# A change to a kernel

A Trainium2 kernel in Tile for eight cores. Each change is traced through the code before it is run; then its result is given, and at the end why.

## The inputs

From the reference program:

~~~python
D_MODEL = 1024
BATCH = 1
SEQ = 1024
DEPTH = 1
N_BRANCHES = 4
MIX_W = D_MODEL // 4
N_GROUPS = 4
GROUP_W = MIX_W // N_GROUPS
POOL_WINDOWS = (2, 4, 8, 16)
SHORT_CONV_K = 3
CONFORMER_CONV_K = 31
CHUNK = 128
COL_POOL = 0
COL_SCONV = MIX_W
COL_CONF = 4 * MIX_W
COL_GMLP = 6 * MIX_W
COL_GATE = 8 * MIX_W
IN_COLS = COL_GATE + N_BRANCHES * D_MODEL
MEM_LEN = 256
N_XA_HEADS = 4
XA_HEAD_DIM = D_MODEL // N_XA_HEADS
N_EXPERTS = 16
N_EXPERT_GROUPS = 4
EXPERTS_PER_GROUP = N_EXPERTS // N_EXPERT_GROUPS
GROUP_SCORE_TOPK = 2
TOP_K = 2
D_EXPERT = D_MODEL // 4
ALPHA = (2 * DEPTH) ** 0.25
BETA = (8 * DEPTH) ** -0.25
LN_EPS = 1e-5
kernel_name = 'hybrid_gated_pool_conv_gmlp_xattn_grouped_moe'
~~~

The reference program's inputs, by name, type and shape, before any split over the cores:

~~~text
x: bfloat16 [1, 1024, 1024]
mem: bfloat16 [1, 256, 1024]
w_in: bfloat16 [1, 1024, 6144]
b_gate: bfloat16 [1, 4096]
pool_w: bfloat16 [1, 4, 64, 64]
pool_scale: bfloat16 [1, 256]
sc_conv_w: bfloat16 [1, 3, 256]
cf_conv_w: bfloat16 [1, 31, 256]
cf_ln_g: bfloat16 [1, 256]
cf_ln_b: bfloat16 [1, 256]
gm_ln_g: bfloat16 [1, 256]
gm_ln_b: bfloat16 [1, 256]
gm_ws: bfloat16 [1, 4, 128, 128]
gm_bs: bfloat16 [1, 4, 128]
w_branch: bfloat16 [1, 4, 256, 1024]
w_out: bfloat16 [1, 1024, 1024]
ln1_g: bfloat16 [1, 1024]
ln1_b: bfloat16 [1, 1024]
xa_wq: bfloat16 [1, 1024, 1024]
xa_wkv: bfloat16 [1, 1024, 2048]
xa_wo: bfloat16 [1, 1024, 1024]
ln2_g: bfloat16 [1, 1024]
ln2_b: bfloat16 [1, 1024]
router_w: bfloat16 [1024, 16]
router_b: bfloat16 [16]
moe_w_gu: bfloat16 [1, 16, 1024, 512]
moe_w_down: bfloat16 [1, 16, 256, 1024]
ln3_g: bfloat16 [1, 1024]
ln3_b: bfloat16 [1, 1024]
~~~

## The kernel

This version passes the check below. Parts that the changes do not touch are left out, as marked.

~~~python
import numpy as np
from contextlib import ExitStack
import concourse.bass as bass
from concourse import mybir
from concourse.libnrt import PhysicalAddress, get_dma_mask_from_physical, logical_to_physical_core_id
from concourse.kernels.custom_comms.operand import DstId, remote_transfer
from concourse.replica_groups import get_hbm_peer
F32 = mybir.dt.float32
BF16 = mybir.dt.bfloat16
ACT = mybir.ActivationFunctionType
ALU = mybir.AluOpType
AX = mybir.AxisListType
POOL = mybir.EngineType.Pool
NCORES = 8
TOK = 128
D = 1024
HALO = 32
TH = TOK + HALO
TP = TH + TOK
NE = 16
CAP = 48
EPS = 1e-5
ALPHA = 2.0 ** 0.25
A2 = 2.0 * ALPHA
GROUPS = [list(range(8))]
def input_shard_spec():
    return {}
def _tables():
# ... lines 29 to 41 left out
    iota = np.tile(np.arange(CAP, dtype=np.float32) - 128.0, (128, 1))
    low = np.tile(np.tril(np.ones((4, 4), np.float32), -1).reshape(1, 16), (128, 1))
    ident = np.eye(128, dtype=np.float32)
# ... lines 45 to 48 left out
def _phys(lg, slot):
    return logical_to_physical_core_id(lg, slot, trn_type="TRN2")
def kernel(tc, ins, outs):
    nc = tc.nc
    out = outs[0]
    V = nc.vector
# ... lines 55 to 59 left out
    def wview(ap):
        return ap.rearrange("(k p) n -> p k n", p=128)
    def after(dma, dep):
        tc.add_manual_dep(dma.ins, dep.ins.name,
                          mybir.DependencyInfo(mybir.DependencyClass.Sync, mybir.DependencyReason.DATA),
                          reason="load order")
    def pair_send(cc, sem, dst, src):
        for arm in tc.SwitchCoreId([POOL], n=128):
            peer = get_hbm_peer(arm.pa)
            cc.remote_dma_fused([remote_transfer(dst_ids=[DstId(rid=peer.peer_routing_id, pnc=peer.peer_pid)],
                                                 dma_engine_mask=peer.peer_dma_mask, remote_sem=sem.sem, src=src, dst=dst)])
        cc.wait_inc(sem, 16, acquire=[dst])
# ... lines 72 to 83 left out
    ):
        def pst(shape, dt=F32):
            return ps.tile(shape, dt, tag="ps", name="ps")
        def pe_warm(n):
            p_ = pst([128, 512])
            for _ in range(n):
                nc.tensor.matmul(p_[:], lhsT=ident, rhs=cst[:, 0:512], start=True, stop=True)
        def pbk(n=512):
            return psb.tile([128, n], F32, tag="pb", name="pb")
        early = ExitStack()
        ep = early.enter_context(tc.sbuf_pool(name="early", bufs=1))
        es = early.enter_context(tc.sbuf_pool(name="esm", bufs=2))
        xo = ap.tile([128, D], BF16, name="xo")
        xh = ep.tile([HALO, D], BF16, name="xh")
        xp = ep.tile([128, D], BF16, name="xp")
        per = cp.tile([128, 35], F32, name="per")
        cst = cp.tile([128, 528 + CAP], BF16, name="cst")
        vr1 = cp.tile([68, 128], BF16, name="vr1")
        bgr = cp.tile([16, 128], BF16, name="bgr")
        vr2 = cp.tile([10, 128], BF16, name="vr2")
        vr3 = cp.tile([32, 128], BF16, name="vr3")
        ident, idhi, idlo, tri, iota = (cst[:, 0:128], cst[:, 128:256], cst[:, 256:384], cst[:, 384:512],
                                        cst[:, 512:512 + CAP])
        low = cst[:, 512 + CAP:528 + CAP]
        ws_in = cp.tile([128, 4, 128], BF16, name="ws_in")
        pw_in = cp.tile([128, 2, 64], BF16, name="pw_in")
        gmrow = cp.tile([1, 512], BF16, name="gmrow")
        memt = ep.tile([128, 2, D], BF16, name="memt")
        wk = ep.tile([128, 8, 128], BF16, name="wk")
        wv = ep.tile([128, 8, 128], BF16, name="wv")
        kvw = wview(ins["xa_wkv"][0])
        wout = wp.tile([128, 8, D], BF16, name="wout", tag="wout")
        wq = wp.tile([128, 8, D], BF16, name="wq", tag="wq")
        kv = ap.tile([128, 8, 512], BF16, name="kv")
        brP = ap.tile([128, 4, 2, 128], BF16, name="brP")
        mgR = ap.tile([128, 4, 128], BF16, name="mgR")
        l1b = cp.tile([128, 2, D], BF16, name="l1b")
        wbr = ep.tile([128, 4, 2, 512], BF16, name="wbr")
        def v128(ap_):
            return ap_.rearrange("(r c) -> r c", c=128)
        def load_in(c0, parts=1):
            t = ep.tile([128, 8, 512], BF16, name="w%d" % c0, tag="w%d" % c0)
            n = 8 // parts
            for q in range(parts):
                nc.sync.dma_start(out=t[:, q * n:q * n + n, :], in_=w_in[:, q * n:q * n + n, c0:c0 + 512])
            return t
        def load_gate(b, dep=None):
            t = ep.tile([128, 8, 512], BF16, name="wg%d" % b, tag=("wg0", "wg1", "w1024", "w1536")[b])
            d = nc.sync.dma_start(out=t[:], in_=w_in[:, :, bass.ds(half * 512 + (2048 + b * 1024), 512)])
            if dep is not None:
                after(d, dep)
            return t
        vpos = {"cf": 0, "sc": 62, "bg": 68, "cf_ln_g": 0, "cf_ln_b": 2, "pool_scale": 4, "gm_bs": 6,
                "ln1_g": 10, "ln1_b": 18, "ln2_g": 26, "ln2_b": 34}
        def vcol(nm, i):
            return vc2[:, vpos[nm] + i:vpos[nm] + i + 1]
        def scw(i):
            return vc1[:, 62 + i:63 + i]
        def rstd_of(mv, eps):
            ve = sp.tile([128, 1], F32, tag="ve", name="ve")
            V.tensor_scalar(ve[:], mv[:, 1:2], eps, None, ALU.add)
            rs = sp.tile([128, 1], F32, tag="rs", name="rs")
            nc.gpsimd.tensor_tensor(rs[:], ve[:], mhalf[:], ALU.pow)
            return rs
# ... lines 148 to 174 left out
        ones1 = cp.tile([1, 128], BF16, name="ones1")
        V.memset(ones1[:], 1.0)
        mhalf = cp.tile([128, 1], F32, name="mhalf")
        V.memset(mhalf[:], -0.5)
        bd = cp.tile([128, 2, 128], BF16, name="bd")
        V.memset(bd[:], 0.0)
        warm = cp.tile([1, 1], F32, name="warm")
        nc.scalar.activation(warm[:], mhalf[0:1, :], ACT.Gelu_apprx_tanh)
        vps = pst([128, 68], BF16)
        nc.tensor.transpose(vps[:], vr1[0:68, :], ident[:68, :68])
        cfb = cp.tile([128, 62], BF16, name="cfb")
        nc.scalar.copy(cfb[:], vps[:, 0:62])
        vc1 = cp.tile([128, 68], F32, name="vc1")
        V.tensor_copy(vc1[:], vps[:])
        xT = ap.tile([128, 8, TP], BF16, name="xT")
        V.tensor_scalar(xh[:], xh[:], per[:HALO, 34:35], None, ALU.mult)
        for k in range(0, 8, 4):
            p1 = pst([128, 4, TH], BF16)
            for j in range(4):
                nc.tensor.transpose(p1[:, j, HALO:TH], xo[:, bass.ts(k + j, 128)], ident)
            for j in range(4):
                nc.tensor.transpose(p1[:, j, 0:HALO], xh[:, bass.ts(k + j, 128)], ident[:HALO, :HALO])
            if k:
                nc.scalar.copy(xT[:, k:k + 4, 0:TH], p1[:])
            else:
                V.tensor_copy(xT[:, k:k + 4, 0:TH], p1[:])
        diag = ep.tile([128, 62, 128], BF16, name="diag")
        nc.gpsimd.tensor_tensor(diag[:, 36:62, :], ident.rearrange("p (o c) -> p o c", o=1).to_broadcast([128, 26, 128]),
                                cfb[:, 36:62].rearrange("p (k o) -> p k o", o=1).to_broadcast([128, 26, 128]), ALU.mult)
        for k in range(24):
            V.tensor_scalar(diag[:, k, :], ident, vc1[:, k:k + 1], None, ALU.mult)
        cc = cca.enter_context(tc.collective(replica_groups=GROUPS, shared_outs=[kv[:], brP[:], mgR[:]], sems=3))
        s_kv, s_br, s_mg = cc.sems
        last_mm = [None]
        def proj2(wt, c, n=TH):
            p_ = pst([128, 2, n])
            for h in range(2):
                for k in range(8):
                    last_mm[0] = nc.tensor.matmul(p_[:, h, :], lhsT=wt[:, k, c + h * 128:c + h * 128 + 128],
                                                  rhs=xT[:, k, TH - n:TH], start=k == 0, stop=k == 7)
            return p_
        pb = proj2(w_cf, 256)
        pa = proj2(w_cf, 0)
        th = ep.tile([128, 2, TH], F32, name="th")
        nc.scalar.activation(th[:], pb[:], ACT.Tanh, scale=0.5)
        z = ep.tile([128, 2, TH], BF16, name="z")
        V.scalar_tensor_tensor(z[:], th[:], 1.0, pa[:], ALU.add, ALU.mult)
        for k in range(24, 36):
            V.tensor_scalar(diag[:, k, :], ident, vc1[:, k:k + 1], None, ALU.mult)
        puv = pst([128, 512])
        for k in range(8):
            nc.tensor.matmul(puv[:], lhsT=xT[:, k, HALO:TH], rhs=w_gm[:, k, :], start=k == 0, stop=k == 7)
        uv = ep.tile([128, 512], F32, name="uv")
        nc.scalar.activation(uv[:], puv[:], ACT.Gelu_apprx_tanh)
        st2 = sp.tile([128, 6], F32, tag="st", name="st")
        mv2 = sp.tile([128, 2], F32, tag="mv", name="mv")
        V.bn_stats(st2[:], uv[:, 256:512])
        V.bn_aggr(mv2[:], st2[:])
        rs2 = rstd_of(mv2, EPS)
        pcv = pst([128, 256])
        for h in range(2):
            for k in range(31):
                nc.tensor.matmul(pcv[:, h * 128:(h + 1) * 128], lhsT=z[:, h, 2 + k:2 + k + 128],
                                 rhs=diag[:, k * 2 + h, :], start=k == 0, stop=k == 30)
        pgb = pst([128, 512])
        nc.tensor.matmul(pgb[:], lhsT=ones1[:], rhs=gmrow[:], start=True, stop=True)
        gmb = ep.tile([128, 512], F32, name="gmb")
        nc.scalar.copy(gmb[:], pgb[:])
        wsm = ep.tile([128, 4, 128], BF16, name="wsm")
        wsT = ep.tile([128, 4, 128], BF16, name="wsT")
        nc.gpsimd.affine_select(wsm[:], ws_in[:], pattern=[[0, 4], [-1, 128]], compare_op=ALU.is_ge, fill=0.0,
                                base=0, channel_multiplier=1)
        pw = pst([128, 4, 128], BF16)
# ... lines 248 to 252 left out
        vc2 = cp.tile([128, 42], F32, name="vc2")
        V.tensor_copy(vc2[:, 0:10], vps2[:])
        halfv = cp.tile([128, 4], F32, name="halfv")
# ... lines 256 to 258 left out
        hbg = cp.tile([128, 16], F32, name="hbg")
        V.tensor_scalar(hbg[:], vps3[:], 0.5, None, ALU.mult)
        vn = ep.tile([128, 256], F32, name="vn")
        vb = ep.tile([128, 256], BF16, name="vb")
# ... lines 263 to 267 left out
        after(nc.sync.dma_start(out=wk[:], in_=kvw[:, :, bass.ds(pid * 128, 128)]), got_s2)
        after(nc.sync.dma_start(out=wv[:], in_=kvw[:, :, bass.ds(pid * 128 + 1024, 128)]), got_s2)
        wgt.append(load_gate(1, got_s2))
        for nm in ("ln1_g", "ln1_b", "ln2_g", "ln2_b"):
            o = vpos[nm] - 10
            after(nc.sync.dma_start(out=vr3[o:o + 8, :], in_=v128(ins[nm][0])), got_s2)
        cg = ep.tile([128, 2, TH], F32, name="cg")
        nc.scalar.copy(cg[:], pcg[:])
        pp_ = pst([128, 8, 128], BF16)
        for k in range(8):
            nc.tensor.transpose(pp_[:, k, :], xp[:, bass.ts(k, 128)], ident)
        nc.scalar.copy(xT[:, :, TH:TP], pp_[:])
        brT = ep.tile([128, 4, 2, 128], BF16, name="brT")
        st = sp.tile([128, 6], F32, tag="st", name="st")
        mv = sp.tile([128, 2], F32, tag="mv", name="mv")
        V.bn_stats(st[:], pcv[:])
        V.bn_aggr(mv[:], st[:])
        rs = rstd_of(mv, 4.0 * EPS)
        cn = ep.tile([128, 256], BF16, name="cn")
        V.tensor_scalar(cn[:], pcv[:], mv[:, 0:1], rs[:], ALU.subtract, ALU.mult)
        pbg = proj2(w_s2, 0, 128)
        bg = ep.tile([128, 2, 128], F32, name="bg")
        nc.scalar.copy(bg[:], pbg[:])
        psv = pst([128, 256])
        for g in range(4):
            nc.tensor.matmul(psv[:, g * 64:(g + 1) * 64], lhsT=wsT[:, g, :], rhs=vb[:, g * 64:(g + 1) * 64],
                             start=True, stop=True)
        dt_ = ep.tile([128, 256], BF16, name="dt_")
        for g in range(4):
            s_ = slice(g * 64, (g + 1) * 64)
            V.scalar_tensor_tensor(dt_[:, s_], psv[:, s_], vcol("gm_bs", g), uv[:, s_], ALU.add, ALU.mult)
        pct = pst([128, 2, 128], BF16)
        for h in range(2):
            nc.tensor.transpose(pct[:, h, :], cn[:, h * 128:(h + 1) * 128], ident)
        for h in range(2):
            yh = es.tile([128, 128], F32, tag="yh", name="yh")
            tn = es.tile([128, 128], F32, tag="tn", name="tn")
            nc.scalar.activation(tn[:], pct[:, h, :], ACT.Tanh, scale=halfv[:, h:h + 1], bias=halfv[:, 2 + h:3 + h])
            V.tensor_scalar(yh[:], pct[:, h, :], halfv[:, h:h + 1], halfv[:, 2 + h:3 + h], ALU.mult, ALU.add)
            V.scalar_tensor_tensor(brT[:, 2, h, :], tn[:], 1.0, yh[:], ALU.add, ALU.mult)
        pxs = proj2(w_s1, 256)
        pz = proj2(w_s1, 0)
        wgt.append(load_gate(2, last_mm[0]))
        pdt = pst([128, 2, 128], BF16)
        for h in range(2):
            nc.tensor.transpose(pdt[:, h, :], dt_[:, h * 128:(h + 1) * 128], ident)
        cx = ep.tile([128, 2, TH], F32, name="cx")
        V.tensor_tensor(cx[:], cg[:], pxs[:], ALU.mult)
        zp = ep.tile([128, 2, TH], F32, name="zp")
# ... lines 317 to 321 left out
        acc = ep.tile([128, 2, 128], F32, name="acc")
# ... lines 323 to 327 left out
        s2 = ep.tile([128, 2, TH], F32, name="s2")
        s4 = ep.tile([128, 2, TH], F32, name="s4")
        s8 = ep.tile([128, TH], F32, name="s8")
        S = ep.tile([128, 2, 128], F32, name="S")
        pl = ep.tile([128, 2, 128], BF16, name="pl")
# ... lines 333 to 341 left out
        pa_ = pst([128, 2, 128])
# ... lines 343 to 345 left out
        def gate(b, mid=None):
            wg = wgt[b]
            gt = ep.tile([128, 4, 256], F32, name="gt%d" % b)
            gts.append(gt)
            for jj in range(0, 4, 2):
                pg = pst([128, 2, 256])
                for j in range(2):
                    c = (jj + j) * 128
                    for k in range(8):
                        mm = nc.tensor.matmul(pg[:, j, :], lhsT=wg[:, k, c:c + 128], rhs=xT[:, k, HALO:TP],
                                              start=k == 0, stop=k == 7)
                for j in range(2):
                    i = b * 4 + jj + j
                    nc.scalar.activation(gt[:, jj + j, :], pg[:, j, :], ACT.Tanh, scale=0.5, bias=hbg[:, i:i + 1])
                if mid is not None and jj == 0:
                    mid()
            return mm
        macc = [ep.tile([128, 4, 128], F32, name="macc%d" % s) for s in range(2)]
        mgO = ap.tile([128, 4, 128], BF16, name="mgO")
        mgP = ap.tile([128, 4, 128], BF16, name="mgP")
        def term(b, s, j0=0, nj=4):
# ... lines 367 to 374 left out
            if b == 0:
                V.scalar_tensor_tensor(macc[s][:, js], gsl, 1.0, pt[:], ALU.add, ALU.mult)
            else:
                tm = es.tile([128, 4, 128], F32, tag="tm", name="tm")
                V.scalar_tensor_tensor(tm[:, 0:nj], gsl, 1.0, pt[:], ALU.add, ALU.mult)
                if b < 3:
                    nc.gpsimd.tensor_tensor(macc[s][:, js], macc[s][:, js], tm[:, 0:nj], ALU.add)
                else:
                    V.tensor_tensor(mg[:, js], macc[s][:, js], tm[:, 0:nj], ALU.add)
        g0 = gate(0)
        for h in range(2):
            nc.tensor.matmul(pa_[:, h, :], lhsT=bd[:, h, :], rhs=pl[:, h, :], start=True, stop=True)
            nc.scalar.activation(brT[:, 0, h, :], pa_[:, h, :], ACT.Identity, scale=vcol("pool_scale", h))
        pair_send(cc, s_br, brP[:], brT[:])
        for b in range(4):
            after(nc.sync.dma_start(out=wbr[:, b], in_=ins["w_branch"][0][b].rearrange("(k p) n -> p k n", p=128)[:, :, bass.ds(half * 512, 512)]), g0)
        wgt.append(load_gate(3, g0))
        memT = ep.tile([128, 8, 256], BF16, name="memT")
        for a in range(2):
# ... lines 394 to 398 left out
        kvs = ep.tile([128, 512], BF16, name="kvs")
# ... lines 400 to 409 left out
        cc.wait_inc(s_kv, 16, acquire=[kv[:]])
# ... lines 411 to 416 left out
        after(nc.sync.dma_start(out=wout[:, 0:4, :], in_=wov[:, bass.ds(half * 4, 4), :]), g1)
        after(nc.sync.dma_start(out=wout[:, 4:8, :], in_=wov[:, bass.ds(((pid + 1) % 2) * 4, 4), :]), g1)
        term(0, 0)
        g2 = gate(2)
        after(nc.sync.dma_start(out=wq[:, :, 0:512], in_=wqv[:, :, 0:512]), g2)
# ... lines 422 to 424 left out
        def mid3():
            term(2, 1)
            term(2, 0)
            term(3, 1, 0, 2)
            term(3, 0, 0, 2)
        gate(3, mid3)
        warm2 = cp.tile([1, 1], F32, name="warm2")
# ... lines 432 to 446 left out
        after(nc.sync.dma_start(out=wq[:, :, 512:1024], in_=wqv[:, :, 512:1024]), own_mg)
# ... lines 448 to 453 left out
        lp = ctx.enter_context(tc.sbuf_pool(name="late", bufs=1, reuse_waits="tile"))
        wo = lp.tile([128, 8, D], BF16, name="wo", tag="wo")
        wgu = lp.tile([128, 2, 8, 512], BF16, name="wgu")
        wdn = lp.tile([128, 2, 2, D], BF16, name="wdn")
        rw = lp.tile([128, 8, NE], BF16, name="rw")
        rb = lp.tile([1, NE], BF16, name="rb")
        l2b = lp.tile([128, 2, D], BF16, name="l2b")
        l3b = lp.tile([128, 2, D], BF16, name="l3b")
# ... lines 462 to 475 left out
        def ln_stats(pb_, eps):
            st = sp.tile([128, 2, 6], F32, tag="lst", name="lst")
            for n in range(2):
                V.bn_stats(st[:, n, :], pb_[n][:])
            mv = sp.tile([128, 2], F32, tag="mv", name="mv")
            V.bn_aggr(mv[:], st[:].rearrange("p a b -> p (a b)"))
            rs = rstd_of(mv, eps)
            nb = sp.tile([128, 1], F32, tag="nb", name="nb")
            V.scalar_tensor_tensor(nb[:], mv[:, 0:1], -1.0, rs[:], ALU.mult, ALU.mult)
            return mv, rs, nb
        def norm_act(o, pb_, n, ln):
            sl = slice(n * 512, (n + 1) * 512)
            nc.scalar.activation(o[:, sl], pb_[n][:], ACT.Identity, scale=ln[1][:], bias=ln[2][:])
        def norm_dve(o, pb_, n, ln):
            sl = slice(n * 512, (n + 1) * 512)
            V.tensor_scalar(o[:, sl], pb_[n][:], ln[0][:, 0:1], ln[1][:], ALU.subtract, ALU.mult)
        ln1 = ln_stats(pb1, 4.0 * EPS)
        x1n = lp.tile([128, D], BF16, name="x1n")
        norm_act(x1n, pb1, 0, ln1)
        norm_dve(x1n, pb1, 1, ln1)
        x1T = lp.tile([128, 8, 128], BF16, name="x1T")
# ... lines 497 to 499 left out
        for k in range(4):
            nc.scalar.activation(x1T[:, k, :], pT[0][:, k, :], ACT.Identity, scale=vcol("ln1_g", k), bias=vcol("ln1_b", k))
            V.tensor_scalar(x1T[:, 4 + k, :], pT[1][:, k, :], vcol("ln1_g", 4 + k), vcol("ln1_b", 4 + k), ALU.mult, ALU.add)
        x1f = lp.tile([128, D], F32, name="x1f")
        x1hi = lp.tile([128, D], BF16, name="x1hi")
        x1lo = lp.tile([128, D], BF16, name="x1lo")
        for n in range(2):
            norm_act(x1f, pb1, n, ln1)
        for n in range(2):
            sl = slice(n * 512, (n + 1) * 512)
            nc.gpsimd.tensor_tensor(x1f[:, sl], x1f[:, sl], l1b[:, 0, sl], ALU.mult)
        qT = lp.tile([128, 8, 128], BF16, name="qT")
        psc = {}
        nmx = sp.tile([128, 4], F32, tag="nmx", name="nmx")
        ssum = sp.tile([128, 4], F32, tag="ssum", name="ssum")
        rsum = sp.tile([128, 4], F32, tag="rsum", name="rsum")
        ex = lp.tile([128, 4, 256], BF16, name="ex")
        PT = lp.tile([128, 8, 128], BF16, name="PT")
        oT = lp.tile([128, 8, 128], BF16, name="oT")
        def q_(h):
            pq = pst([128, 2, 128])
            for j in range(2):
                c = (2 * h + j) * 128
                for k in range(8):
                    nc.tensor.matmul(pq[:, j, :], lhsT=wq[:, k, c:c + 128], rhs=x1T[:, k, :], start=k == 0, stop=k == 7)
            V.tensor_scalar(qT[:, 2 * h:2 * h + 2, :], pq[:], 1.0 / 16.0, None, ALU.mult)
        def s_(h):
            hs = slice(h, h + 1)
            psc[h] = pbk(256)
            for j in range(2):
                nc.tensor.matmul(psc[h][:], lhsT=qT[:, 2 * h + j, :], rhs=kv[:, 2 * h + j, 0:256], start=j == 0, stop=j == 1)
            V.tensor_reduce(nmx[:, hs], psc[h][:], AX.X, ALU.max, negate=True)
            nc.scalar.activation(ex[:, h, :], psc[h][:], ACT.Exp, bias=nmx[:, hs], accum_out=ssum[:, hs])
        def sm_(h):
            hs = slice(h, h + 1)
            V.reciprocal(rsum[:, hs], ssum[:, hs])
            V.tensor_scalar(ex[:, h, :], ex[:, h, :], rsum[:, hs], 1.0 / ALPHA, ALU.mult, ALU.mult)
        def t_(h):
            pp = pst([128, 2, 128], BF16)
            for a in range(2):
                nc.tensor.transpose(pp[:, a, :], ex[:, h, a * 128:(a + 1) * 128], ident)
            nc.scalar.copy(PT[:, 2 * h:2 * h + 2, :], pp[:])
        def o_(h):
            po = pst([128, 2, 128])
            for j in range(2):
                for a in range(2):
                    nc.tensor.matmul(po[:, j, :], lhsT=kv[:, 2 * h + j, 256 + a * 128:384 + a * 128],
                                     rhs=PT[:, 2 * h + a, :], start=a == 0, stop=a == 1)
            V.tensor_copy(oT[:, 2 * h:2 * h + 2, :], po[:])
        pb2 = []
        def hi_(n):
            sl = slice(n * 512, (n + 1) * 512)
            nc.scalar.copy(x1hi[:, sl], x1f[:, sl])
            nc.gpsimd.tensor_tensor(x1lo[:, sl], x1f[:, sl], x1hi[:, sl], ALU.subtract)
        q_(0)
        q_(1)
        s_(0)
        q_(2)
        sm_(0)
        s_(1)
        t_(0)
        q_(3)
        sm_(1)
        s_(2)
        hi_(0)
        t_(1)
        o_(0)
        sm_(2)
        s_(3)
        hi_(1)
        t_(2)
        o_(1)
        sm_(3)
        for n in range(2):
            sl = slice(n * 512, (n + 1) * 512)
            pb2.append(pbk())
            nc.tensor.matmul(pb2[n][:], lhsT=ones1[:], rhs=l1b[0:1, 1, sl], start=True, stop=False)
            nc.tensor.matmul(pb2[n][:], lhsT=ident, rhs=x1hi[:, sl], start=False, stop=False)
            nc.tensor.matmul(pb2[n][:], lhsT=ident, rhs=x1lo[:, sl], start=False, stop=False)
            if n == 0:
                t_(3)
                o_(2)
        o_(3)
        for n in range(2):
            sl = slice(n * 512, (n + 1) * 512)
            for k in range(8):
                nc.tensor.matmul(pb2[n][:], lhsT=oT[:, k, :], rhs=wo[:, k, sl], start=False, stop=k == 7)
        pe_warm(10)
        identf = lp.tile([128, 128], F32, name="identf")
        nc.gpsimd.tensor_copy(identf[:], ident)
        onesf = lp.tile([1, 128], F32, name="onesf")
        nc.gpsimd.memset(onesf[:], 1.0)
        rwf = lp.tile([128, 8, NE], F32, name="rwf")
        nc.gpsimd.tensor_copy(rwf[:], rw[:])
        rwg = lp.tile([128, 8, NE], F32, name="rwg")
        o = vpos["ln2_g"]
        nc.gpsimd.tensor_tensor(rwg[:], rwf[:], vc2[:, o:o + 8].rearrange("p (k o) -> p k o", o=1).to_broadcast([128, 8, NE]), ALU.mult)
        prb = pst([1, NE])
        for k in range(8):
            nc.tensor.matmul(prb[:], lhsT=vcol("ln2_b", k), rhs=rwf[:, k, :], start=k == 0, stop=k == 7)
        crow = lp.tile([1, NE], F32, name="crow")
        V.tensor_tensor(crow[:], prb[:], rb[:], ALU.add)
        rwh = lp.tile([128, 8, NE], BF16, name="rwh")
        rwl = lp.tile([128, 8, NE], BF16, name="rwl")
        nc.gpsimd.tensor_copy(rwh[:], rwg[:])
        nc.gpsimd.tensor_tensor(rwl[:], rwg[:], rwh[:], ALU.subtract)
        ln2 = ln_stats(pb2, EPS / (ALPHA * ALPHA))
        x2f = lp.tile([128, D], F32, name="x2f")
        norm_act(x2f, pb2, 0, ln2)
        norm_dve(x2f, pb2, 1, ln2)
        x2n = lp.tile([128, D], BF16, name="x2n")
        for n in range(2):
            nc.gpsimd.tensor_copy(x2n[:, n * 512:(n + 1) * 512], x2f[:, n * 512:(n + 1) * 512])
        pT = [pst([128, 4, 128]) for _ in range(2)]
        xhi = [lp.tile([128, 4, 128], BF16, name="xhi%d" % b) for b in range(2)]
        xlo = [lp.tile([128, 4, 128], BF16, name="xlo%d" % b) for b in range(2)]
# ... lines 616 to 620 left out
        for b in range(2):
            nc.scalar.copy(xhi[b][:], pT[b][:])
            V.tensor_tensor(xlo[b][:], pT[b][:], xhi[b][:], ALU.subtract)
        for b in range(2):
            for k in range(4):
                for r_ in (rwh, rwl):
                    nc.tensor.matmul(plg[:], lhsT=xhi[b][:, k, :], rhs=r_[:, b * 4 + k, :], start=False, stop=False)
        for b in range(2):
            for k in range(4):
                nc.tensor.matmul(plg[:], lhsT=xlo[b][:, k, :], rhs=rwh[:, b * 4 + k, :], start=False, stop=b == 1 and k == 3)
        pe_warm(10)
        e_ = sp.tile([128, NE], F32, tag="e_", name="e_")
        nc.scalar.activation(e_[:], plg[:], ACT.Exp, scale=-1.0)
        V.tensor_scalar(e_[:], e_[:], 1.0, None, ALU.add)
        sc = lp.tile([128, 4, 4], F32, name="sc")
        V.reciprocal(sc[:].rearrange("p g e -> p (g e)"), e_[:])
        warm3 = cp.tile([1, 1], F32, name="warm3")
        nc.scalar.activation(warm3[:], e_[0:1, 0:1], ACT.Silu)
        def rank(v, g, name):
            d_ = lp.tile([128, g, 4, 4], F32, name="d" + name)
            t_ = lp.tile([128, g, 4, 4], F32, name="t" + name)
            r_ = lp.tile([128, g, 4], F32, name="r" + name)
            V.tensor_tensor(d_[:], v.rearrange("p g (o j) -> p g o j", o=1).to_broadcast([128, g, 4, 4]),
                            v.rearrange("p g (i o) -> p g i o", o=1).to_broadcast([128, g, 4, 4]), ALU.subtract)
            lw = low.rearrange("p (o i j) -> p o i j", o=1, i=4).to_broadcast([128, g, 4, 4])
            V.scalar_tensor_tensor(t_[:], d_[:], 0.0, lw, ALU.is_equal, ALU.mult)
            V.scalar_tensor_tensor(t_[:], d_[:], 0.0, t_[:], ALU.is_gt, ALU.add)
            V.tensor_reduce(r_[:], t_[:], AX.X, ALU.add)
            return r_
        rk = rank(sc[:], 4, "e")
        top = lp.tile([128, 4, 4], F32, name="top")
        V.tensor_scalar(top[:], rk[:], 1.5, None, ALU.is_lt)
        vals = lp.tile([128, 4, 4], F32, name="vals")
        V.scalar_tensor_tensor(vals[:], rk[:], 1.5, sc[:], ALU.is_lt, ALU.mult)
        gs = lp.tile([128, 1, 4], F32, name="gs")
        V.tensor_reduce(gs[:, 0, :], vals[:], AX.X, ALU.add)
        gr = rank(gs[:], 1, "g")
        first = gr[:, 0, :].rearrange("p (g o) -> p g o", o=1).to_broadcast([128, 4, 4])
        sel = lp.tile([128, NE], BF16, name="sel")
        V.scalar_tensor_tensor(sel[:].rearrange("p (g e) -> p g e", g=4), first, 0.5, top[:], ALU.is_lt, ALU.mult)
        ppos = pst([128, NE])
        nc.tensor.matmul(ppos[:], lhsT=tri, rhs=sel[:], start=True, stop=True)
        S1 = [lp.tile([128, 8, CAP], BF16, name="S1%d" % e) for e in range(2)]
        pposv = ppos[:].rearrange("p (c e o) -> p e c o", e=2, o=1)
        for e in range(2):
            V.tensor_tensor(S1[e][:], iota.rearrange("p (o j) -> p o j", o=1).to_broadcast([128, 8, CAP]),
                            pposv[:, e].to_broadcast([128, 8, CAP]), ALU.is_equal)
        xs = [lp.tile([128, 2, 8, 4, CAP], BF16, name="xs%d" % e) for e in range(2)]
        xr = [lp.tile([128, 2, 8, 4, CAP], BF16, name="xr%d" % e) for e in range(2)]
        yr = lp.tile([128, 8192], BF16, name="yr", tag="wo")
        yrv = [yr[:, 0:4096].rearrange("p (r c) -> p r c", r=8), yr[:, 4096:6144].rearrange("p (r c) -> p r c", r=8),
               yr[:, 6144:8192].rearrange("p (r c) -> p r c", r=8)]
        allo = wp.tile([128, 2, 7, 512], BF16, name="allo", tag="wq")
        ccb = ctx.enter_context(ExitStack())
        cc = ccb.enter_context(tc.collective(replica_groups=GROUPS, sems=9,
                                             shared_outs=[xr[0][:], xr[1][:], yr[:], allo[:]]))
        s_x, s_y, s_o = cc.sems[0:4], cc.sems[4:7], cc.sems[7:9]
        def dispatch(e, kh, pool):
            for k4 in range(4):
                k = kh * 4 + k4
                p_ = pool()
                pv_ = p_[:, 0:8 * CAP].rearrange("p (s c) -> p s c", s=8)
                nc.tensor.matmul(pv_, lhsT=x2n[:, bass.ts(k, 128)], rhs=S1[e][:], start=True, stop=True)
                if k % 2:
                    nc.scalar.activation(xs[e][:, kh, :, k4, :], pv_, ACT.Identity, scale=vcol("ln2_g", k), bias=vcol("ln2_b", k))
                else:
                    V.tensor_scalar(xs[e][:, kh, :, k4, :], pv_, vcol("ln2_g", k), vcol("ln2_b", k), ALU.mult, ALU.add)
            sem = s_x[e * 2 + kh]
            cc.remote_dma_broadcast_einops(xr[e][:, kh].rearrange("p r k c -> p r (k c)"),
                                           xs[e][:, kh].rearrange("p s k c -> p s (k c)"),
                                           remote_sem=sem, rearrange="R p S f -> S p R f")
            cc.wait_inc(sem, 16, acquire=[xr[e][:, kh]])
        for kh in range(2):
            dispatch(0, kh, lambda: pst([128, 512]))
        pe_warm(8)
        x2b = lp.tile([128, D], BF16, name="x2b")
        for n in range(2):
            sl = slice(n * 512, (n + 1) * 512)
            nc.gpsimd.tensor_tensor(x2b[:, sl], x2f[:, sl], l2b[:, 0, sl], ALU.mult)
        cu = lp.tile([128, 4, 4], F32, name="cu")
        cuf = cu[:].rearrange("p g e -> p (g e)")
        V.scalar_tensor_tensor(cu[:], first, 0.5, vals[:], ALU.is_lt, ALU.mult)
        csum = sp.tile([128, 1], F32, tag="cs", name="cs")
        V.tensor_reduce(csum[:], cuf, AX.X, ALU.add)
        V.tensor_scalar(csum[:], csum[:], ALPHA, None, ALU.mult)
        V.reciprocal(csum[:], csum[:])
        comb = lp.tile([128, NE], F32, name="comb")
        V.tensor_scalar(comb[:], cuf, csum[:], None, ALU.mult)
        combv = comb[:].rearrange("p (c e o) -> p e c o", e=2, o=1)
        G0 = lp.tile([128, 2, 8, 2, 64], BF16, name="G0")
        G = lp.tile([128, 2, 8, 128], BF16, name="G")
        nc.gpsimd.memset(G0[:], 0.0)
        hT = lp.tile([128, 2, 2, 8, 64], BF16, name="hT")
        nc.gpsimd.memset(hT[:], 0.0)
        ysd = wp.tile([128, 8192], BF16, name="ysd", tag="wout")
        ysv = [ysd[:, 0:4096].rearrange("p (r c) -> p r c", r=8), ysd[:, 4096:6144].rearrange("p (r c) -> p r c", r=8),
               ysd[:, 6144:8192].rearrange("p (r c) -> p r c", r=8)]
        def y_send(i):
            cc.remote_dma_broadcast_einops(yrv[i], ysv[i], remote_sem=s_y[i], rearrange="R p S f -> S p R f")
            cc.wait_inc(s_y[i], 16, acquire=[yrv[i]])
        def combine(e, dst, src, last):
            for c in range(8):
                for h in range(2):
                    hs = slice(h * 64, h * 64 + 64)
                    nc.tensor.matmul(dst(h), lhsT=G[hs, e, c, :], rhs=src[hs, c, :], start=False, stop=last and c == 7)
        for e in range(2):
            pgu = [pst([128, 8, CAP]) for _ in range(4)]
            for kh in range(2):
                for i in range(4):
                    c = (i % 2) * 256 + (i // 2) * 128
                    for k in range(4):
                        nc.tensor.matmul(pgu[i][:], lhsT=wgu[:, e, kh * 4 + k, c:c + 128], rhs=xr[e][:, kh, :, k, :],
                                         start=kh == 0 and k == 0, stop=kh == 1 and k == 3)
                    if kh and i % 2:
                        f = i // 2
                        sg = sp.tile([128, 8, CAP], F32, tag="sg", name="sg")
                        nc.scalar.activation(sg[:], pgu[i - 1][:], ACT.Silu)
                        V.tensor_tensor(hT[:, e, f, :, 0:CAP], sg[:], pgu[i][:], ALU.mult)
                if e == 0 and kh == 0:
                    for q in range(2):
                        dispatch(1, q, pbk)
            if e == 0:
                for e2 in range(2):
                    for h in range(2):
                        V.tensor_tensor(G0[:, e2, :, h, 0:CAP], S1[e2][:], combv[:, e2].to_broadcast([128, 8, CAP]), ALU.mult)
                    for c in range(0, 8, 4):
                        pgt = psb.tile([128, 4, 128], BF16, tag="pb", name="pgt")
                        for j in range(4):
                            nc.tensor.transpose(pgt[:, j, :], G0[:, e2, c + j].rearrange("p h j -> p (h j)"), ident)
                        V.tensor_copy(G[:, e2, c:c + 4, :], pgt[:])
                pf = [pbk(), pbk()]
                for n in range(2):
                    sl = slice(n * 512, (n + 1) * 512)
                    nc.tensor.matmul(pf[n][:], lhsT=ones1[:], rhs=l2b[0:1, 1, sl], start=True, stop=False)
                    nc.tensor.matmul(pf[n][:], lhsT=ident, rhs=x2b[:, sl], start=False, stop=False)
                for r_ in range(8):
                    p_ = pst([128, 512])
                    for f in range(2):
# ... lines 759 to 761 left out
                    if r_ % 2:
                        V.tensor_copy(ysv[0][:, r_, :], p_[:])
                    else:
                        nc.scalar.copy(ysv[0][:, r_, :], p_[:])
                y_send(0)
            else:
                for q in range(2):
                    for r_ in range(0, 8, 2):
                        p_ = pst([128, 2, 256])
                        for r2 in range(2):
# ... lines 772 to 776 left out
                        if r_ % 4:
                            V.tensor_copy(ysv[1 + q][:, r_:r_ + 2, :], p_[:])
                        else:
                            nc.scalar.copy(ysv[1 + q][:, r_:r_ + 2, :], p_[:])
                    y_send(1 + q)
        combine(0, lambda h: pf[h][:], yrv[0], False)
        for q in range(2):
            if q:
                pe_warm(3)
            combine(1, lambda h: pf[h][:, q * 256:(q + 1) * 256], yrv[1 + q], q == 1)
        st = sp.tile([128, 2, 6], F32, tag="lst", name="lst")
        for n in range(2):
            V.bn_stats(st[:, n, :], pf[n][:])
        mv = sp.tile([128, 2], F32, tag="mv", name="mv")
        V.bn_aggr(mv[:], st[:].rearrange("p a b -> p (a b)"))
        rs = rstd_of(mv, EPS / (ALPHA * ALPHA))
        x3g = lp.tile([128, D], F32, name="x3g")
        of = lp.tile([128, D], BF16, name="of")
# ... lines 795 to 823 left out
~~~

## The check

Each version is built for the chip and then run in the instruction-level simulator with its race detector on. The run must end, and the outputs must be finite and agree with the reference within bounds. A version can fail by a data race, a semaphore race, a deadlock, NaN or inf, wrong values, a read of memory that it has not written, or a refusal by the build. The simulator fills memory that was never written with NaN and refuses most reads of bytes that still belong to an earlier tile. Tile gives a tile its slot at its first write; tiles of one tag take their slots in the order in which the code first writes them, while other ready work may be reordered; a deadlock over slots is found when the kernel is built.

## Change 1, to the kernel above

~~~diff
--- before.py
+++ after.py
@@ -182,8 +182,6 @@
         nc.scalar.activation(warm[:], mhalf[0:1, :], ACT.Gelu_apprx_tanh)
         vps = pst([128, 68], BF16)
         nc.tensor.transpose(vps[:], vr1[0:68, :], ident[:68, :68])
-        cfb = cp.tile([128, 62], BF16, name="cfb")
-        nc.scalar.copy(cfb[:], vps[:, 0:62])
         vc1 = cp.tile([128, 68], F32, name="vc1")
         V.tensor_copy(vc1[:], vps[:])
         xT = ap.tile([128, 8, TP], BF16, name="xT")
@@ -198,11 +196,11 @@
                 nc.scalar.copy(xT[:, k:k + 4, 0:TH], p1[:])
             else:
                 V.tensor_copy(xT[:, k:k + 4, 0:TH], p1[:])
-        diag = ep.tile([128, 62, 128], BF16, name="diag")
-        nc.gpsimd.tensor_tensor(diag[:, 36:62, :], ident.rearrange("p (o c) -> p o c", o=1).to_broadcast([128, 26, 128]),
-                                cfb[:, 36:62].rearrange("p (k o) -> p k o", o=1).to_broadcast([128, 26, 128]), ALU.mult)
-        for k in range(24):
-            V.tensor_scalar(diag[:, k, :], ident, vc1[:, k:k + 1], None, ALU.mult)
+        identf = cp.tile([128, 128], F32, name="identf")
+        nc.gpsimd.tensor_copy(identf[:], ident)
+        diag = ep.tile([128, 31, 128], BF16, name="diag")
+        for k in range(31):
+            V.tensor_scalar(diag[:, k, :], ident, vc1[:, 2 * k:2 * k + 1], None, ALU.mult)
         cc = cca.enter_context(tc.collective(replica_groups=GROUPS, shared_outs=[kv[:], brP[:], mgR[:]], sems=3))
         s_kv, s_br, s_mg = cc.sems
         last_mm = [None]
@@ -219,8 +217,15 @@
         nc.scalar.activation(th[:], pb[:], ACT.Tanh, scale=0.5)
         z = ep.tile([128, 2, TH], BF16, name="z")
         V.scalar_tensor_tensor(z[:], th[:], 1.0, pa[:], ALU.add, ALU.mult)
-        for k in range(24, 36):
-            V.tensor_scalar(diag[:, k, :], ident, vc1[:, k:k + 1], None, ALU.mult)
+        cac = [ep.tile([128, 128], F32, name="cac%d" % i) for i in range(2)]
+        for k in range(31):
+            a_, zk, wk_ = cac[k % 2], z[:, 1, 2 + k:130 + k], vc1[:, 2 * k + 1:2 * k + 2]
+            if k < 2:
+                V.tensor_scalar(a_[:], zk, wk_, None, ALU.mult)
+            else:
+                V.scalar_tensor_tensor(a_[:], zk, wk_, a_[:], ALU.mult, ALU.add)
+        cacc = ep.tile([128, 128], F32, name="cacc")
+        V.tensor_tensor(cacc[:], cac[0][:], cac[1][:], ALU.add)
         puv = pst([128, 512])
         for k in range(8):
             nc.tensor.matmul(puv[:], lhsT=xT[:, k, HALO:TH], rhs=w_gm[:, k, :], start=k == 0, stop=k == 7)
@@ -231,11 +236,9 @@
         V.bn_stats(st2[:], uv[:, 256:512])
         V.bn_aggr(mv2[:], st2[:])
         rs2 = rstd_of(mv2, EPS)
-        pcv = pst([128, 256])
-        for h in range(2):
-            for k in range(31):
-                nc.tensor.matmul(pcv[:, h * 128:(h + 1) * 128], lhsT=z[:, h, 2 + k:2 + k + 128],
-                                 rhs=diag[:, k * 2 + h, :], start=k == 0, stop=k == 30)
+        pcv = pbk(256)
+        for k in range(31):
+            nc.tensor.matmul(pcv[:, 0:128], lhsT=z[:, 0, 2 + k:2 + k + 128], rhs=diag[:, k, :], start=k == 0, stop=k == 30)
         pgb = pst([128, 512])
         nc.tensor.matmul(pgb[:], lhsT=ones1[:], rhs=gmrow[:], start=True, stop=True)
         gmb = ep.tile([128, 512], F32, name="gmb")
@@ -278,13 +281,6 @@
             nc.tensor.transpose(pp_[:, k, :], xp[:, bass.ts(k, 128)], ident)
         nc.scalar.copy(xT[:, :, TH:TP], pp_[:])
         brT = ep.tile([128, 4, 2, 128], BF16, name="brT")
-        st = sp.tile([128, 6], F32, tag="st", name="st")
-        mv = sp.tile([128, 2], F32, tag="mv", name="mv")
-        V.bn_stats(st[:], pcv[:])
-        V.bn_aggr(mv[:], st[:])
-        rs = rstd_of(mv, 4.0 * EPS)
-        cn = ep.tile([128, 256], BF16, name="cn")
-        V.tensor_scalar(cn[:], pcv[:], mv[:, 0:1], rs[:], ALU.subtract, ALU.mult)
         pbg = proj2(w_s2, 0, 128)
         bg = ep.tile([128, 2, 128], F32, name="bg")
         nc.scalar.copy(bg[:], pbg[:])
@@ -296,15 +292,6 @@
         for g in range(4):
             s_ = slice(g * 64, (g + 1) * 64)
             V.scalar_tensor_tensor(dt_[:, s_], psv[:, s_], vcol("gm_bs", g), uv[:, s_], ALU.add, ALU.mult)
-        pct = pst([128, 2, 128], BF16)
-        for h in range(2):
-            nc.tensor.transpose(pct[:, h, :], cn[:, h * 128:(h + 1) * 128], ident)
-        for h in range(2):
-            yh = es.tile([128, 128], F32, tag="yh", name="yh")
-            tn = es.tile([128, 128], F32, tag="tn", name="tn")
-            nc.scalar.activation(tn[:], pct[:, h, :], ACT.Tanh, scale=halfv[:, h:h + 1], bias=halfv[:, 2 + h:3 + h])
-            V.tensor_scalar(yh[:], pct[:, h, :], halfv[:, h:h + 1], halfv[:, 2 + h:3 + h], ALU.mult, ALU.add)
-            V.scalar_tensor_tensor(brT[:, 2, h, :], tn[:], 1.0, yh[:], ALU.add, ALU.mult)
         pxs = proj2(w_s1, 256)
         pz = proj2(w_s1, 0)
         wgt.append(load_gate(2, last_mm[0]))
@@ -381,10 +368,28 @@
                     nc.gpsimd.tensor_tensor(macc[s][:, js], macc[s][:, js], tm[:, 0:nj], ALU.add)
                 else:
                     V.tensor_tensor(mg[:, js], macc[s][:, js], tm[:, 0:nj], ALU.add)
-        g0 = gate(0)
+        nc.tensor.transpose(pcv[:, 128:256], cacc[:], identf[:])
+        def pool_mm():
+            for h in range(2):
+                nc.tensor.matmul(pa_[:, h, :], lhsT=bd[:, h, :], rhs=pl[:, h, :], start=True, stop=True)
+                nc.scalar.activation(brT[:, 0, h, :], pa_[:, h, :], ACT.Identity, scale=vcol("pool_scale", h))
+        st = sp.tile([128, 6], F32, tag="st", name="st")
+        mv = sp.tile([128, 2], F32, tag="mv", name="mv")
+        V.bn_stats(st[:], pcv[:])
+        V.bn_aggr(mv[:], st[:])
+        rs = rstd_of(mv, 4.0 * EPS)
+        cn = ep.tile([128, 256], BF16, name="cn")
+        V.tensor_scalar(cn[:], pcv[:], mv[:, 0:1], rs[:], ALU.subtract, ALU.mult)
+        g0 = gate(0, pool_mm)
+        pct = pst([128, 2, 128], BF16)
         for h in range(2):
-            nc.tensor.matmul(pa_[:, h, :], lhsT=bd[:, h, :], rhs=pl[:, h, :], start=True, stop=True)
-            nc.scalar.activation(brT[:, 0, h, :], pa_[:, h, :], ACT.Identity, scale=vcol("pool_scale", h))
+            nc.tensor.transpose(pct[:, h, :], cn[:, h * 128:(h + 1) * 128], ident)
+        for h in range(2):
+            yh = es.tile([128, 128], F32, tag="yh", name="yh")
+            tn = es.tile([128, 128], F32, tag="tn", name="tn")
+            nc.scalar.activation(tn[:], pct[:, h, :], ACT.Tanh, scale=halfv[:, h:h + 1], bias=halfv[:, 2 + h:3 + h])
+            V.tensor_scalar(yh[:], pct[:, h, :], halfv[:, h:h + 1], halfv[:, 2 + h:3 + h], ALU.mult, ALU.add)
+            V.scalar_tensor_tensor(brT[:, 2, h, :], tn[:], 1.0, yh[:], ALU.add, ALU.mult)
         pair_send(cc, s_br, brP[:], brT[:])
         for b in range(4):
             after(nc.sync.dma_start(out=wbr[:, b], in_=ins["w_branch"][0][b].rearrange("(k p) n -> p k n", p=128)[:, :, bass.ds(half * 512, 512)]), g0)
@@ -508,6 +513,17 @@
         for n in range(2):
             sl = slice(n * 512, (n + 1) * 512)
             nc.gpsimd.tensor_tensor(x1f[:, sl], x1f[:, sl], l1b[:, 0, sl], ALU.mult)
+        onesf = lp.tile([1, 128], F32, name="onesf")
+        nc.gpsimd.memset(onesf[:], 1.0)
+        rwf = lp.tile([128, 8, NE], F32, name="rwf")
+        nc.gpsimd.tensor_copy(rwf[:], rw[:])
+        rwg = lp.tile([128, 8, NE], F32, name="rwg")
+        o = vpos["ln2_g"]
+        nc.gpsimd.tensor_tensor(rwg[:], rwf[:], vc2[:, o:o + 8].rearrange("p (k o) -> p k o", o=1).to_broadcast([128, 8, NE]), ALU.mult)
+        rwh = lp.tile([128, 8, NE], BF16, name="rwh")
+        rwl = lp.tile([128, 8, NE], BF16, name="rwl")
+        nc.gpsimd.tensor_copy(rwh[:], rwg[:])
+        nc.gpsimd.tensor_tensor(rwl[:], rwg[:], rwh[:], ALU.subtract)
         qT = lp.tile([128, 8, 128], BF16, name="qT")
         psc = {}
         nmx = sp.tile([128, 4], F32, tag="nmx", name="nmx")
@@ -551,58 +567,46 @@
             sl = slice(n * 512, (n + 1) * 512)
             nc.scalar.copy(x1hi[:, sl], x1f[:, sl])
             nc.gpsimd.tensor_tensor(x1lo[:, sl], x1f[:, sl], x1hi[:, sl], ALU.subtract)
+        def resid(n):
+            sl = slice(n * 512, (n + 1) * 512)
+            pb2.append(pbk())
+            nc.tensor.matmul(pb2[n][:], lhsT=ones1[:], rhs=l1b[0:1, 1, sl], start=True, stop=False)
+            nc.tensor.matmul(pb2[n][:], lhsT=ident, rhs=x1hi[:, sl], start=False, stop=False)
+            nc.tensor.matmul(pb2[n][:], lhsT=ident, rhs=x1lo[:, sl], start=False, stop=False)
         q_(0)
         q_(1)
         s_(0)
         q_(2)
+        s_(1)
         sm_(0)
-        s_(1)
+        q_(3)
+        hi_(0)
+        s_(2)
+        sm_(1)
         t_(0)
-        q_(3)
-        sm_(1)
-        s_(2)
-        hi_(0)
+        hi_(1)
+        s_(3)
+        sm_(2)
         t_(1)
         o_(0)
-        sm_(2)
-        s_(3)
-        hi_(1)
         t_(2)
         o_(1)
         sm_(3)
-        for n in range(2):
-            sl = slice(n * 512, (n + 1) * 512)
-            pb2.append(pbk())
-            nc.tensor.matmul(pb2[n][:], lhsT=ones1[:], rhs=l1b[0:1, 1, sl], start=True, stop=False)
-            nc.tensor.matmul(pb2[n][:], lhsT=ident, rhs=x1hi[:, sl], start=False, stop=False)
-            nc.tensor.matmul(pb2[n][:], lhsT=ident, rhs=x1lo[:, sl], start=False, stop=False)
-            if n == 0:
-                t_(3)
-                o_(2)
+        resid(0)
+        t_(3)
+        o_(2)
+        resid(1)
         o_(3)
         for n in range(2):
             sl = slice(n * 512, (n + 1) * 512)
             for k in range(8):
                 nc.tensor.matmul(pb2[n][:], lhsT=oT[:, k, :], rhs=wo[:, k, sl], start=False, stop=k == 7)
-        pe_warm(10)
-        identf = lp.tile([128, 128], F32, name="identf")
-        nc.gpsimd.tensor_copy(identf[:], ident)
-        onesf = lp.tile([1, 128], F32, name="onesf")
-        nc.gpsimd.memset(onesf[:], 1.0)
-        rwf = lp.tile([128, 8, NE], F32, name="rwf")
-        nc.gpsimd.tensor_copy(rwf[:], rw[:])
-        rwg = lp.tile([128, 8, NE], F32, name="rwg")
-        o = vpos["ln2_g"]
-        nc.gpsimd.tensor_tensor(rwg[:], rwf[:], vc2[:, o:o + 8].rearrange("p (k o) -> p k o", o=1).to_broadcast([128, 8, NE]), ALU.mult)
         prb = pst([1, NE])
         for k in range(8):
             nc.tensor.matmul(prb[:], lhsT=vcol("ln2_b", k), rhs=rwf[:, k, :], start=k == 0, stop=k == 7)
         crow = lp.tile([1, NE], F32, name="crow")
         V.tensor_tensor(crow[:], prb[:], rb[:], ALU.add)
-        rwh = lp.tile([128, 8, NE], BF16, name="rwh")
-        rwl = lp.tile([128, 8, NE], BF16, name="rwl")
-        nc.gpsimd.tensor_copy(rwh[:], rwg[:])
-        nc.gpsimd.tensor_tensor(rwl[:], rwg[:], rwh[:], ALU.subtract)
+        pe_warm(12)
         ln2 = ln_stats(pb2, EPS / (ALPHA * ALPHA))
         x2f = lp.tile([128, D], F32, name="x2f")
         norm_act(x2f, pb2, 0, ln2)
@@ -628,7 +632,7 @@
         for b in range(2):
             for k in range(4):
                 nc.tensor.matmul(plg[:], lhsT=xlo[b][:, k, :], rhs=rwh[:, b * 4 + k, :], start=False, stop=b == 1 and k == 3)
-        pe_warm(10)
+        pe_warm(11)
         e_ = sp.tile([128, NE], F32, tag="e_", name="e_")
         nc.scalar.activation(e_[:], plg[:], ACT.Exp, scale=-1.0)
         V.tensor_scalar(e_[:], e_[:], 1.0, None, ALU.add)
@@ -662,7 +666,7 @@
         nc.tensor.matmul(ppos[:], lhsT=tri, rhs=sel[:], start=True, stop=True)
         S1 = [lp.tile([128, 8, CAP], BF16, name="S1%d" % e) for e in range(2)]
         pposv = ppos[:].rearrange("p (c e o) -> p e c o", e=2, o=1)
-        for e in range(2):
+        def slots(e):
             V.tensor_tensor(S1[e][:], iota.rearrange("p (o j) -> p o j", o=1).to_broadcast([128, 8, CAP]),
                             pposv[:, e].to_broadcast([128, 8, CAP]), ALU.is_equal)
         xs = [lp.tile([128, 2, 8, 4, CAP], BF16, name="xs%d" % e) for e in range(2)]
@@ -690,26 +694,40 @@
                                            xs[e][:, kh].rearrange("p s k c -> p s (k c)"),
                                            remote_sem=sem, rearrange="R p S f -> S p R f")
             cc.wait_inc(sem, 16, acquire=[xr[e][:, kh]])
-        for kh in range(2):
-            dispatch(0, kh, lambda: pst([128, 512]))
-        pe_warm(8)
         x2b = lp.tile([128, D], BF16, name="x2b")
         for n in range(2):
             sl = slice(n * 512, (n + 1) * 512)
             nc.gpsimd.tensor_tensor(x2b[:, sl], x2f[:, sl], l2b[:, 0, sl], ALU.mult)
+        slots(0)
+        dispatch(0, 0, lambda: pst([128, 512]))
+        slots(1)
+        dispatch(0, 1, lambda: pst([128, 512]))
         cu = lp.tile([128, 4, 4], F32, name="cu")
         cuf = cu[:].rearrange("p g e -> p (g e)")
+        csum = sp.tile([128, 1], F32, tag="cs", name="cs")
+        comb = lp.tile([128, NE], F32, name="comb")
         V.scalar_tensor_tensor(cu[:], first, 0.5, vals[:], ALU.is_lt, ALU.mult)
-        csum = sp.tile([128, 1], F32, tag="cs", name="cs")
         V.tensor_reduce(csum[:], cuf, AX.X, ALU.add)
-        V.tensor_scalar(csum[:], csum[:], ALPHA, None, ALU.mult)
-        V.reciprocal(csum[:], csum[:])
-        comb = lp.tile([128, NE], F32, name="comb")
-        V.tensor_scalar(comb[:], cuf, csum[:], None, ALU.mult)
+        nc.gpsimd.tensor_scalar(comb[:], cuf, csum[:], 1.0 / ALPHA, ALU.divide, ALU.mult)
         combv = comb[:].rearrange("p (c e o) -> p e c o", e=2, o=1)
         G0 = lp.tile([128, 2, 8, 2, 64], BF16, name="G0")
         G = lp.tile([128, 2, 8, 128], BF16, name="G")
         nc.gpsimd.memset(G0[:], 0.0)
+        for e in range(2):
+            nc.gpsimd.tensor_tensor(G0[:, e, :, :, 0:CAP], S1[e][:].rearrange("p c (o j) -> p c o j", o=1).to_broadcast([128, 8, 2, CAP]),
+                                    combv[:, e].rearrange("p c (o q) -> p c o q", o=1).to_broadcast([128, 8, 2, CAP]), ALU.mult)
+        pf = [pbk(), pbk()]
+        for n in range(2):
+            sl = slice(n * 512, (n + 1) * 512)
+            nc.tensor.matmul(pf[n][:], lhsT=ones1[:], rhs=l2b[0:1, 1, sl], start=True, stop=False)
+            nc.tensor.matmul(pf[n][:], lhsT=ident, rhs=x2b[:, sl], start=False, stop=False)
+        pe_warm(3)
+        def g_transpose(e):
+            for c in range(0, 8, 4):
+                pgt = psb.tile([128, 4, 128], BF16, tag="pb", name="pgt")
+                for j in range(4):
+                    nc.tensor.transpose(pgt[:, j, :], G0[:, e, c + j].rearrange("p h j -> p (h j)"), ident)
+                nc.scalar.copy(G[:, e, c:c + 4, :], pgt[:])
         hT = lp.tile([128, 2, 2, 8, 64], BF16, name="hT")
         nc.gpsimd.memset(hT[:], 0.0)
         ysd = wp.tile([128, 8192], BF16, name="ysd", tag="wout")
@@ -739,20 +757,9 @@
                 if e == 0 and kh == 0:
                     for q in range(2):
                         dispatch(1, q, pbk)
+                    g_transpose(0)
+                    g_transpose(1)
             if e == 0:
-                for e2 in range(2):
-                    for h in range(2):
-                        V.tensor_tensor(G0[:, e2, :, h, 0:CAP], S1[e2][:], combv[:, e2].to_broadcast([128, 8, CAP]), ALU.mult)
-                    for c in range(0, 8, 4):
-                        pgt = psb.tile([128, 4, 128], BF16, tag="pb", name="pgt")
-                        for j in range(4):
-                            nc.tensor.transpose(pgt[:, j, :], G0[:, e2, c + j].rearrange("p h j -> p (h j)"), ident)
-                        V.tensor_copy(G[:, e2, c:c + 4, :], pgt[:])
-                pf = [pbk(), pbk()]
-                for n in range(2):
-                    sl = slice(n * 512, (n + 1) * 512)
-                    nc.tensor.matmul(pf[n][:], lhsT=ones1[:], rhs=l2b[0:1, 1, sl], start=True, stop=False)
-                    nc.tensor.matmul(pf[n][:], lhsT=ident, rhs=x2b[:, sl], start=False, stop=False)
                 for r_ in range(8):
                     p_ = pst([128, 512])
                     for f in range(2):
@@ -765,6 +772,7 @@
                         nc.scalar.copy(ysv[0][:, r_, :], p_[:])
                 y_send(0)
             else:
+                combine(0, lambda h: pf[h][:], yrv[0], False)
                 for q in range(2):
                     for r_ in range(0, 8, 2):
                         p_ = pst([128, 2, 256])
@@ -779,7 +787,6 @@
                         else:
                             nc.scalar.copy(ysv[1 + q][:, r_:r_ + 2, :], p_[:])
                     y_send(1 + q)
-        combine(0, lambda h: pf[h][:], yrv[0], False)
         for q in range(2):
             if q:
                 pe_warm(3)
~~~

### Trace

1. The hunks in diff order.
- `cfb` [128,62] and its ScalarE copy are removed.
- `identf` moves from `lp` to `cp`. `diag` goes from [128,62,128] to [128,31,128], and all of it is filled on VectorE.
- `cac0`, `cac1` and `cacc` are added in `ep`. The second channel half of the convolution moves to VectorE.
- `pcv` moves from tag `ps` to tag `pb`. Only columns 0:128 are matmul output.
- The `st/mv/rs/cn` block and the `pct/yh/tn` block move to either side of `gate(0, pool_mm)`. A transpose of `cacc` fills `pcv[:, 128:256]`.
- `onesf`, `rwf`, `rwg`, `rwh` and `rwl` move ahead of attention. The attention calls are reordered, `resid` is a function, and warm counts change.
- `slots(e)` is split. `x2b`, `comb`, `G0` and `pf` come before the expert loop.
- `comb` uses a GpSimd divide, `G0` is written by GpSimd, and `G` is copied by ScalarE.
- `combine(0, ...)` moves into the `e == 1` pass.

2. Does the split convolution keep its taps? The old tap k for half h used `diag[:, k * 2 + h, :]`, built from column 2k+h. The new `diag[:, k, :]` uses `vc1[:, 2 * k:2 * k + 1]`: k=0 reads column 0, k=15 column 30, k=30 column 60. The VectorE half uses `vc1[:, 2 * k + 1:2 * k + 2]`: columns 1, 31 and 61. Both index the 62 tap columns of `vc1`, which `V.tensor_copy(vc1[:], vps[:])` writes first. The `z[:, 1, 2 + k:130 + k]` windows are 2:130, 17:145 and 32:160, and the last ends exactly at TH=160. Taps and bounds agree.

3. Who writes `cac` before it is read? Trip k=0 writes `cac[0]` and k=1 writes `cac[1]`, both through `V.tensor_scalar`. k=2 is the first accumulate on `cac[0]`, and k=30 the last on it; k=29 is the last on `cac[1]`. Consecutive VectorE trips touch different tiles, but trip k reads what k-2 wrote. The Trainium skill says the DRAIN after each VectorE instruction does not make a same-engine read-after-write safe, though one VectorE instruction in between, as trip k-1 is here, removed the stale reads it measured. The accesses are to Tile tiles, so Tile records the read-after-write and emits the wait. The operands are legal: bf16 and fp32 inputs in SBUF, an fp32 per-partition scalar, all starting at partition 0.

4. Is `pcv` assembled correctly? `cacc` is [channel, token] in fp32. `nc.tensor.transpose(pcv[:, 128:256], cacc[:], identf[:])` gives [token, channel] in an fp32 PSUM tile of 1 KiB, inside one bank. `identf` is written by `nc.gpsimd.tensor_copy(identf[:], ident)`, SBUF to SBUF, long before. The transpose starts after the 31-matmul group in columns 0:128 has its `stop`. The Trainium skill's PSUM page says a first matmul clears the bank's written bits, not its data, and no later matmul adds to columns 0:128. `V.bn_stats(st[:], pcv[:])` follows with all 256 columns written.

5. Can `pcv` in tag `pb` block a slot? It is held from the convolution to `V.tensor_scalar(cn[:], pcv[:], ...)`. The printed code between has no other `pbk` call. Its release needs the `cac` chain, `cacc` and the transpose, none of which needs a later `pb` tile. Users in left-out lines cannot be counted. Any later `pb` tile waits on a chain that can finish by itself.

6. Does `gate(0, pool_mm)` change the order of `ps` slots dangerously? First writes are now `pg` (jj=0), `pa_`, `pg` (jj=2). Each has a ScalarE reader directly after it. `pa_` needs `bd` and `pl`, both produced earlier. `brT[:, 0]` is written in `pool_mm` and `brT[:, 2]` in the `tn/yh` loop after the gate. Both come before `pair_send(cc, s_br, brP[:], brT[:])`, so the send reads finished halves. `cn` is written before `pct` transposes it.

7. Attention order. For h=0: `q_(0)`, `s_(0)`, `sm_(0)`, `t_(0)`, `o_(0)`. For h=2: `q_(2)`, `s_(2)`, `sm_(2)`, `t_(2)`, then `o_(2)` after `t_(3)`. For h=3: `q_(3)`, `s_(3)`, `sm_(3)`, `t_(3)`, `o_(3)`. Every consumer follows its producer. `hi_(0)` and `hi_(1)` follow the GpSimd scaling of `x1f` and precede `resid(0)` and `resid(1)`. The `pb` order is psc 0 to 3, then `pb2[0]`, `pb2[1]`. Each `psc` ends at its Exp, so two slots would already be enough. The `wo` accumulation follows both `resid` groups with `start=False`.

8. The moved router constants: `rwf` reads `rw`, whose load is in left-out lines placed before. `rwg` reads `vc2`, as it did at the old place. `prb` reads `rwf` afterwards. `identf` leaves `lp` (512 bytes less) and enters `cp` (512 more, less 124 for `cfb`). In `ep`, `diag` loses 7936 bytes and the three new tiles add 1536. Space is not a concern.

9. Is `S1` ready for each use? `slots(0)` precedes `dispatch(0, 0, ...)`; `slots(1)` precedes `G0` and `dispatch(1, q, pbk)`. The `ppos` bank is held across the four `pst` tiles of `dispatch(0, 0)`. Each of those is released by its own VectorE or ScalarE reader, so they can rotate through the remaining `ps` slots. `pgu` already needs four at once, so at least three remain.

10. Is the new `comb` the same number? Old: cu · 1/(ALPHA·sum). New: cu/sum · 1/ALPHA. Equal up to rounding. `csum`, `cuf` and `comb` are SBUF tiles, so GpSimd touches no PSUM. Whether the builder accepts `ALU.divide` on GpSimd is not stated by the Trainium skill; this remains a small risk.

11. `G0` shapes: the output `G0[:, e, :, :, 0:CAP]` is [128,8,2,48]. `S1` broadcasts with strides 48, 0, 1; `combv[:, e]` is [128,8,1], split to [128,8,1,1], with strides 2, 0, 0. That is a partition dim and three free dims. Columns 48:64 keep the zeros of `nc.gpsimd.memset(G0[:], 0.0)`. The eight GpSimd cores could run past each other between memset and product, yet partitions match core for core, and Tile tracks the overlap.

12. Can early `pf` starve tag `pb`? `pf[0]` and `pf[1]` now hold two slots until the final LayerNorm. The later `pb` users are eight dispatch tiles and four `pgt` tiles, all needed before `combine` can finish. With two slots in total this would be a deadlock; with three or more the transient tiles rotate, since each is released by one copy. The count is in left-out lines. The old code sends `dispatch(1, ...)` to `pbk` while four `pgu` tiles occupy `ps`, which fits an even four and four split of eight banks, though it does not prove it.

13. `combine(0, ...)` in the `e == 1` pass: it reads `yrv[0]`, acquired by `cc.wait_inc(s_y[0], 16, acquire=[yrv[i]])` in the `e == 0` pass. Every core sends part 0 before this point, so no core waits for a peer that waits on it. `pf` was opened with `start=True` over all 512 columns, nothing reopens those banks, and the last `combine` sets `stop`. `G` is complete from `g_transpose(0)` and `g_transpose(1)` in the `e == 0, kh == 0` branch.

14. Weighing: no certain fault appears. The riskiest new access is the long hold of `pf` against later `pb` tiles, closed only if the pool has at least three slots, followed by the GpSimd divide. The new data paths are closed by `V.tensor_tensor(cacc[:], ...)` before its transpose and by `slots(1)` before `G0`. The forecast is a pass, with deadlock as the main alternative.

Verdict before the run: it passes the check (chance of passing: 77 in 100).

### Result

The version was refused by the build.

~~~text
AssertionError: tensor_scalar on nc.gpsimd: op0=divide and op1=mult must each be one of bypass, add, subtract, mult, max, min, is_equal, is_gt, is_ge, is_le, is_lt, the Pool engine's TENSOR_SCALAR op set (neuron-cc: NCC_IXCG966 "Instruction engine check failed (Pool)"; a bit-vector op pair is a Vector-engine-only form there, NCC_IBIR766). not_equal and the bit-vector ops run on nc.vector.tensor_scalar; divide, pow, mod and abs_max on neither engine's tensor_scalar
~~~

## Trying a fix

Step 10 named this risk: the message's `op0=divide` and `op1=mult` belong to the new `comb` line. Only `divide` is outside the listed Pool set. `V.reciprocal` on `csum` lets Pool keep the product with two `mult` operations; no other printed `tensor_scalar` is on Pool.

~~~diff
--- before.py
+++ after.py
@@ -709,5 +709,6 @@
         V.scalar_tensor_tensor(cu[:], first, 0.5, vals[:], ALU.is_lt, ALU.mult)
         V.tensor_reduce(csum[:], cuf, AX.X, ALU.add)
-        nc.gpsimd.tensor_scalar(comb[:], cuf, csum[:], 1.0 / ALPHA, ALU.divide, ALU.mult)
+        V.reciprocal(csum[:], csum[:])
+        nc.gpsimd.tensor_scalar(comb[:], cuf, csum[:], 1.0 / ALPHA, ALU.mult, ALU.mult)
         combv = comb[:].rearrange("p (c e o) -> p e c o", e=2, o=1)
         G0 = lp.tile([128, 2, 8, 2, 64], BF16, name="G0")
~~~

Both operations are now in the listed set, and cu · (1/sum) · (1/ALPHA) is the same weight up to rounding. `csum` is rewritten in place after its only other reader position, and Tile orders the Pool read after it. No tile or byte is added. What remains is a fault that the refusal hid, chiefly the `pb` slots that `pf` now holds longer; a pass is expected. Chance of passing: 80 in 100.

The patched version passed the check.

The run confirms that the refusal is gone and that, with `pf` opened early, no slot deadlock remains; the patched version was not run on a chip. The patch cures the fault and adds no order beyond the data's own. It gives up only the division inside the Pool instruction: the reciprocal goes back to VectorE, and the product stays on Pool. Putting the whole `comb` product on `V`, as before, was another place to mend. The "only other reader position" of `csum` in the try is the reciprocal itself; no earlier instruction reads `csum`.

## Why change 1 failed

The rule comes from the message: a `tensor_scalar` takes only the operations in its engine's set, and division is in neither engine's, so moving the instruction back to VectorE alone would not have helped. Before the change, `V.reciprocal(csum[:], csum[:])` followed by a multiply kept division out of that instruction. Shapes, memory and values play no part.

On a chip. The build refuses this version, so no program exists and nothing reaches a chip.

The trace in hindsight. Step 10 reached the right line and the right operation, then left `ALU.divide` as "a small risk", and step 14 ranked it below a slot deadlock in `pb` and wrote, falsely, that no certain fault appears. Legality of the operation was thus carried as unsettled while the forecast said pass. The printed code gave a warning: the old lines spelled the division as `V.reciprocal` followed by `ALU.mult`, `sm_` does likewise, and no other printed line uses `ALU.divide`. The printed `ALU.pow` stands in `nc.gpsimd.tensor_tensor`, a different instruction, so it gives no cover.

The deadlock that step 14 gave as the main alternative is not borne out: the patched version keeps `pf = [pbk(), pbk()]` early, and its build accepts it.

Step 8's byte counts are right as sizes before padding: `cfb`, 62 bf16 elements, takes 124 bytes a partition. SBUF tiles are padded, so the space really freed or taken can differ by a few bytes. The conclusion about space stands.

To carry over. When a change gives a `tensor_scalar` a new operation or moves it to another engine, check each operation against the set that this instruction takes on that engine; an operation used in `tensor_tensor` proves nothing for `tensor_scalar`.
